# Finer-grained reloads of the gate and residual tensors in the merge phase, and a reordered ScalarE start-up sequence

A Trainium2 kernel in raw Bass, reviewed for correctness before it was run.

## The reference

~~~python
import math
import functools
import jax
import jax.numpy as jnp
from jax import lax
import numpy as np
D_MODEL = 1024
BATCH = 1
SEQ = 512
DEPTH = 1
DEC_BATCH = 8
DEC_SEQ = 8
PAST_LEN = 2048
PAGE_SIZE = 128
N_HEADS = 8
HEAD_DIM = 128
HD_ATT = N_HEADS * HEAD_DIM
ATT_SCALE = HEAD_DIM ** -0.5
N_IDX_HEADS = 8
IDX_DIM = 64
IDX_SCALE = IDX_DIM ** -0.5 * N_IDX_HEADS ** -0.5
TOPK_MAX = 256
Q_BLOCK = 32
N_BUCKETS = 32
MAX_DISTANCE = 128
CHUNK = 128
SG_GROUPS = 8
SG_GROUP_DIM = 128
D_SG = SG_GROUPS * SG_GROUP_DIM
D_FF = 2816
CONV_W = 3
EPS = 1e-6
IN_SPLIT_SIZES = (HD_ATT, HD_ATT, HD_ATT, N_IDX_HEADS * IDX_DIM, N_IDX_HEADS, IDX_DIM, D_SG, D_SG, D_MODEL, D_MODEL)
W_IN_COLS = sum(IN_SPLIT_SIZES)
kernel_name = 'hybrid_dsa_gmlp_convffn_step'
def rmsnorm(x, g):
    xf = x.astype(jnp.float32)
    y = xf * lax.rsqrt(jnp.mean(xf * xf, axis=-1, keepdims=True) + EPS)
    return (y * g.astype(jnp.float32)).astype(x.dtype)
def rel_bucket(dist):
    n = jnp.maximum(dist, 0)
    max_exact = N_BUCKETS // 2
    nf = jnp.maximum(n, max_exact).astype(jnp.float32)
    large = max_exact + (jnp.log(nf / max_exact) / math.log(MAX_DISTANCE / max_exact)
                         * (N_BUCKETS - max_exact)).astype(jnp.int32)
    return jnp.where(n < max_exact, n, jnp.minimum(large, N_BUCKETS - 1))
def project(xn, w_in):
    B, T, _ = xn.shape
    h = xn @ w_in
    offs = np.cumsum(IN_SPLIT_SIZES)[:-1].tolist()
    q, k, v, iq, iw, ik, su, sv, ga, gb = jnp.split(h, offs, axis=-1)
    return (q.reshape(B, T, N_HEADS, HEAD_DIM), k.reshape(B, T, N_HEADS, HEAD_DIM),
            v.reshape(B, T, N_HEADS, HEAD_DIM), iq.reshape(B, T, N_IDX_HEADS, IDX_DIM),
            iw, ik, su, sv, ga, gb)
def dsa_select(iq, iw, ik, q_pos, topk):
    rel = jax.nn.relu(jnp.einsum('bthd,bsd->bths', iq, ik).astype(jnp.float32))
    score = jnp.einsum('bths,bth->bts', rel, iw.astype(jnp.float32)) * IDX_SCALE
    key_pos = jnp.arange(ik.shape[1], dtype=jnp.int32)
    score = jnp.where(key_pos[None, None, :] <= q_pos[None, :, None], score, -jnp.inf)
    _, idx = lax.top_k(score, topk)
    valid = idx <= q_pos[None, :, None]
    return idx, valid
def dsa_attend(q, k_sel, v_sel, idx, valid, q_pos, rel_bias):
    B, T = q.shape[:2]
    logits = jnp.einsum('bthd,btkhd->bthk', q, k_sel).astype(jnp.float32) * ATT_SCALE
    bias = rel_bias[rel_bucket(q_pos[None, :, None] - idx)]
    logits = logits + jnp.swapaxes(bias, -1, -2).astype(jnp.float32)
    logits = jnp.where(valid[:, :, None, :], logits, -jnp.inf)
    p = jax.nn.softmax(logits, axis=-1).astype(v_sel.dtype)
    out = jnp.einsum('bthk,btkhd->bthd', p, v_sel)
    return out.reshape(B, T, HD_ATT)
def dsa_prompt(q, k, v, iq, iw, ik, rel_bias):
    B, S = q.shape[:2]
    topk = min(TOPK_MAX, S // 4)
    gather = jax.vmap(lambda rows, ids: rows[ids])
    def block(i):
        s0 = i * Q_BLOCK
        qb = lax.dynamic_slice_in_dim(q, s0, Q_BLOCK, axis=1)
        iqb = lax.dynamic_slice_in_dim(iq, s0, Q_BLOCK, axis=1)
        iwb = lax.dynamic_slice_in_dim(iw, s0, Q_BLOCK, axis=1)
        q_pos = s0 + jnp.arange(Q_BLOCK, dtype=jnp.int32)
        idx, valid = dsa_select(iqb, iwb, ik, q_pos, topk)
        return dsa_attend(qb, gather(k, idx), gather(v, idx), idx, valid, q_pos, rel_bias)
    out = lax.map(block, jnp.arange(S // Q_BLOCK, dtype=jnp.int32))
    return jnp.swapaxes(out, 0, 1).reshape(B, S, HD_ATT)
def dsa_sample(q, k, v, iq, iw, ik, cache_k, cache_v, cache_idx_k, page_table, rel_bias):
    DB, DS = q.shape[:2]
    past = page_table.shape[1] * PAGE_SIZE
    topk = min(TOPK_MAX, (past + DS) // 4)
    ik_past = cache_idx_k[page_table].reshape(DB, past, IDX_DIM)
    ik_all = jnp.concatenate([ik_past.astype(ik.dtype), ik], axis=1)
    q_pos = past + jnp.arange(DS, dtype=jnp.int32)
    idx, valid = dsa_select(iq, iw, ik_all, q_pos, topk)
    is_past = (idx < past)[..., None, None]
    pidx = jnp.minimum(idx, past - 1)
    phys = jax.vmap(lambda pt, ids: pt[ids])(page_table, pidx // PAGE_SIZE)
    slot = pidx % PAGE_SIZE
    nidx = jnp.clip(idx - past, 0, DS - 1)
    gather = jax.vmap(lambda rows, ids: rows[ids])
    k_sel = jnp.where(is_past, cache_k[phys, slot].astype(k.dtype), gather(k, nidx))
    v_sel = jnp.where(is_past, cache_v[phys, slot].astype(v.dtype), gather(v, nidx))
    return dsa_attend(q, k_sel, v_sel, idx, valid, q_pos, rel_bias)
def spatial_gating(su, sv, g, w_s, b):
    B, T, _ = su.shape
    u = jax.nn.gelu(su)
    v = rmsnorm(jax.nn.gelu(sv), g)
    n_chunks = -(-T // CHUNK)
    pad = n_chunks * CHUNK - T
    vc = jnp.pad(v, ((0, 0), (0, pad), (0, 0))).reshape(B, n_chunks, CHUNK, SG_GROUPS, SG_GROUP_DIM)
    causal = jnp.tril(jnp.ones((CHUNK, CHUNK), dtype=bool))
    w_causal = jnp.where(causal[None], w_s, 0).astype(vc.dtype)
    s = jnp.einsum('gts,bcsgd->bctgd', w_causal, vc) + b.T[:, :, None]
    s = s.reshape(B, n_chunks * CHUNK, D_SG)[:, :T]
    return u * s, v
def conv_ffn(xn, conv_state, w_up, conv_w, conv_b, w_down):
    T = xn.shape[1]
    h = xn @ w_up
    hp = jnp.concatenate([conv_state.astype(h.dtype), h], axis=1)
    c = conv_b
    for j in range(CONV_W):
        c = c + conv_w[j] * hp[:, j:j + T]
    gate, val = jnp.split(c, 2, axis=-1)
    return (jax.nn.silu(gate) * val) @ w_down, hp[:, T:]
def trunk_layer(x, conv_state, attend, norm_mix_g, w_in, sg_norm_g, sg_w_s, sg_b, w_branch_a, w_branch_b,
                w_out, norm_ffn_g, w_up, ffn_conv_w, ffn_conv_b, w_down):
    xn = rmsnorm(x, norm_mix_g)
    q, k, v, iq, iw, ik, su, sv, ga, gb = project(xn, w_in)
    o_a = attend(q, k, v, iq, iw, ik)
    o_b, sg_v = spatial_gating(su, sv, sg_norm_g, sg_w_s, sg_b)
    merged = jax.nn.sigmoid(ga) * (o_a @ w_branch_a) + jax.nn.sigmoid(gb) * (o_b @ w_branch_b)
    x = x + merged @ w_out
    h, new_conv = conv_ffn(rmsnorm(x, norm_ffn_g), conv_state, w_up, ffn_conv_w, ffn_conv_b, w_down)
    return x + h, (k, v, ik, new_conv, sg_v)
def setup_inputs(seed: int = 0) -> dict:
    key = jax.random.key(seed)
    ks = jax.random.split(key, 24)
    f32 = jnp.float32
    n_pages = PAST_LEN // PAGE_SIZE
    n_used = DEC_BATCH * n_pages
    n_phys = n_used + n_used // 4
    def nrm(k, shape, scale=1.0):
        return jax.random.normal(k, shape, f32) * scale
    page_table = jax.random.permutation(ks[6], n_phys)[:n_used].reshape(DEC_BATCH, n_pages).astype(jnp.int32)
    return {
        'x_prompt': nrm(ks[0], (BATCH, SEQ, D_MODEL)),
        'x_sample': nrm(ks[1], (DEC_BATCH, DEC_SEQ, D_MODEL)),
        'cache_k': nrm(ks[2], (DEPTH, n_phys, PAGE_SIZE, N_HEADS, HEAD_DIM)),
        'cache_v': nrm(ks[3], (DEPTH, n_phys, PAGE_SIZE, N_HEADS, HEAD_DIM)),
        'cache_idx_k': nrm(ks[4], (DEPTH, n_phys, PAGE_SIZE, IDX_DIM)),
        'state_ffn_conv': nrm(ks[5], (DEPTH, DEC_BATCH, CONV_W - 1, 2 * D_FF)),
        'page_table': page_table,
        'rel_bias': nrm(ks[7], (N_BUCKETS, N_HEADS), 0.5),
        'norm_mix_g': 1.0 + nrm(ks[8], (DEPTH, D_MODEL), 0.05),
        'w_in': nrm(ks[9], (DEPTH, D_MODEL, W_IN_COLS), D_MODEL ** -0.5),
        'sg_norm_g': 1.0 + nrm(ks[10], (DEPTH, D_SG), 0.05),
        'sg_w_s': nrm(ks[11], (DEPTH, SG_GROUPS, CHUNK, CHUNK), CHUNK ** -0.5),
        'sg_b': 1.0 + nrm(ks[12], (DEPTH, SG_GROUPS, CHUNK), 0.05),
        'w_branch_a': nrm(ks[13], (DEPTH, HD_ATT, D_MODEL), HD_ATT ** -0.5),
        'w_branch_b': nrm(ks[14], (DEPTH, D_SG, D_MODEL), D_SG ** -0.5),
        'w_out': nrm(ks[15], (DEPTH, D_MODEL, D_MODEL), D_MODEL ** -0.5),
        'norm_ffn_g': 1.0 + nrm(ks[16], (DEPTH, D_MODEL), 0.05),
        'w_up': nrm(ks[17], (DEPTH, D_MODEL, 2 * D_FF), D_MODEL ** -0.5),
        'ffn_conv_w': nrm(ks[18], (DEPTH, CONV_W, 2 * D_FF), CONV_W ** -0.5),
        'ffn_conv_b': nrm(ks[19], (DEPTH, 2 * D_FF), 0.01),
        'w_down': nrm(ks[20], (DEPTH, D_FF, D_MODEL), D_FF ** -0.5),
        'norm_final_g': 1.0 + nrm(ks[21], (D_MODEL,), 0.05),
    }
def reference(x_prompt, x_sample, cache_k, cache_v, cache_idx_k, state_ffn_conv, page_table, rel_bias,
              norm_mix_g, w_in, sg_norm_g, sg_w_s, sg_b, w_branch_a, w_branch_b, w_out, norm_ffn_g,
              w_up, ffn_conv_w, ffn_conv_b, w_down, norm_final_g):
    yp, ys = x_prompt, x_sample
    kp_l, vp_l, ikp_l, cp_l = [], [], [], []
    ks_l, vs_l, iks_l, cs_l, sgs_l = [], [], [], [], []
    for l in range(DEPTH):
        lw = (norm_mix_g[l], w_in[l], sg_norm_g[l], sg_w_s[l], sg_b[l], w_branch_a[l], w_branch_b[l],
              w_out[l], norm_ffn_g[l], w_up[l], ffn_conv_w[l], ffn_conv_b[l], w_down[l])
        attend_p = functools.partial(dsa_prompt, rel_bias=rel_bias)
        attend_s = functools.partial(dsa_sample, cache_k=cache_k[l], cache_v=cache_v[l],
                                     cache_idx_k=cache_idx_k[l], page_table=page_table, rel_bias=rel_bias)
        conv0 = jnp.zeros((yp.shape[0], CONV_W - 1, 2 * D_FF), yp.dtype)
        yp, (kp, vp, ikp, cp, _) = trunk_layer(yp, conv0, attend_p, *lw)
        ys, (k_s, v_s, ik_s, c_s, sg_s) = trunk_layer(ys, state_ffn_conv[l], attend_s, *lw)
        kp_l.append(kp); vp_l.append(vp); ikp_l.append(ikp); cp_l.append(cp)
        ks_l.append(k_s); vs_l.append(v_s); iks_l.append(ik_s); cs_l.append(c_s); sgs_l.append(sg_s)
    y_prompt = rmsnorm(yp, norm_final_g)
    y_sample = rmsnorm(ys, norm_final_g)
    return (y_prompt, y_sample,
            jnp.stack(kp_l), jnp.stack(vp_l), jnp.stack(ikp_l), jnp.stack(cp_l),
            jnp.stack(ks_l), jnp.stack(vs_l), jnp.stack(iks_l), jnp.stack(cs_l), jnp.stack(sgs_l))
_drawn_inputs = setup_inputs
def setup_inputs(seed=0):
    import zlib
    import numpy as np
    out = dict(_drawn_inputs(seed))
    spreads = {}
    factors = {'sg_b': 3.138, 'ffn_conv_b': 8.0}
    for name, (base, spread) in spreads.items():
        noise = np.random.default_rng([zlib.crc32(name.encode()), seed]).standard_normal(out[name].shape)
        drawn = base * np.exp(spread * noise) if base else spread * noise
        out[name] = jnp.asarray(drawn.astype(out[name].dtype))
    for name, factor in factors.items():
        out[name] = (out[name] * factor).astype(out[name].dtype)
    return out
~~~

## The kernel before

This version passed the check below.

Parts that the change does not touch are left out, as marked.

~~~python
import math
from contextlib import ExitStack
import numpy as np
import concourse.bass as bass
from concourse import mybir
F32 = mybir.dt.float32
F32R = mybir.dt.float32r
I32 = mybir.dt.int32
ALU = mybir.AluOpType
ACT = mybir.ActivationFunctionType
AX_X = mybir.AxisListType.X
P = 128
D = 1024
KT = D // P
TP = 512
NB_, NS = 8, 8
TS = NB_ * NS
T = TP + TS
HALF = T // 2
R = 5
H, HD = 8, 128
IDX = 64
PAGE, NPAGES = 128, 16
PAST = PAGE * NPAGES
NKEY = PAST + NS
NPG = NPAGES + 1
NCOL = NPG * PAGE
FF = 2816
FB = FF // P
TOPK_P, TOPK_S = 128, 256
EPS = 1e-6
ATT_SCALE = HD ** -0.5
IDX_SCALE = IDX ** -0.5 * 8 ** -0.5
NEG = -float(2 ** 120)
MARK = -3.4028234663852886e38
ARENA = 16512
BIASW = 384
COL = dict(q=0, k=1024, v=2048, iq=3072, iw=3584, ik=3592, su=3656, sv=4680, ga=5704, gb=6728)
SP_OFF = [0, 128, 384, 768]
SP_COLS = 1280
_CONST = [('ident', 128), ('newcausal', 8), ('newblock', 64), ('caus', 128), ('bd', 64), ('rep', 64),
          ('swap', 128), ('dup', 128), ('selp', 512), ('selT', 256), ('hmask', 8), ('bucket', BIASW)]
KEPT = 6
# ... lines 44 to 47 left out
NCONST = _at
NKEPT = sum(w for _, w in _CONST[:KEPT])
def shape_constants():
# ... lines 51 to 73 left out
    put('newcausal', np.where(t[None, :] <= np.tile(t, NB_)[:, None], 0.0, NEG))
# ... lines 75 to 79 left out
    put('rep', (t[:, None] == np.tile(t, NB_)[None, :]).astype(np.float32))
# ... lines 81 to 87 left out
def hybrid_kernel(nc, x_prompt, x_sample, cache_k, cache_v, cache_idx_k, state_ffn_conv, page_table, rel_bias,
# ... lines 89 to 93 left out
    bias_scr = nc.dram_tensor("bias_scratch", (P, H, BIASW), F32, kind="Internal").ap()
    mask_scr = nc.dram_tensor("mask_scratch", (TS, NCOL), F32, kind="Internal").ap()
    sv_scr = nc.dram_tensor("sv_scratch", (R, P, D), F32, kind="Internal").ap()
    side_scr = {k: nc.dram_tensor(f"{k}_scratch", (P, KT, T), F32, kind="Internal").ap() for k in ('ga', 'gb', 'su')}
    x_scr = [nc.dram_tensor(f"x_scratch{i}", (P, KT, T), F32, kind="Internal").ap() for i in range(2)]
# ... lines 99 to 112 left out
    single, pair = Singles(4), Pairs()
    side = ([('sv', c, r) for c in range(4) for r in range(R)] + [('ga', c) for c in range(8)]
            + [('gb', c) for c in range(8)] + [('su', c) for c in range(8)])
    SIDE_B = [(1, 1), (1, 1), (1, 1), (1, 1), (1, 2), (1, 2), (1, 2), (1, 2)]
    two, three = {7: 1, 16: 1}, {4: 1, 10: 1, 16: 1}
    SIDE_V = [two, two, two, three, two, two, three, {4: 1, 10: 1}]
# ... lines 119 to 210 left out
    for g in range(8):
        single.add('sg', g)
        single.add('sgs', g)
    for kind in ('wb', 'out'):
        for c in range(8):
            pair.add(kind, c)
# ... lines 217 to 223 left out
    for c in range(8):
        pair.add('dn', c)
    single.add('ho', 0)
    single.add('ho', 1)
# ... lines 228 to 232 left out
    NW, NH = 3, 2
# ... lines 234 to 245 left out
    for k in ('v', 'sv'):
        for i in range(4):
            add_chunk((k, i), 1, (k, i, R - 1))
    for k in ('ga', 'gb', 'su', 'wa', 'wb', 'out'):
        for i in range(4):
            add_chunk((k, i), 1, (k, 2 * i + 1))
    for f in range(FB):
        add_chunk(('up', f), 2, ('up', f, 1))
    DOWN = [(0, 0), (1, 0), (0, 1), (1, 1)] + [(c, kh) for c in range(2, 8) for kh in range(2)]
    for c, kh in DOWN:
        add_chunk(('dn', c, kh), 1, ('dn', c))
    ctx = ExitStack()
    with ctx:
# ... lines 259 to 262 left out
        BLK = KT * T
# ... lines 264 to 278 left out
        ST = at("ST", o_st, 120)
        VT = at("VT", o_vt, 200)
        ones = at("ones", o_ones, P)
        PTAB = at("PTAB", o_ptab, NB_ * NPAGES, I32, 1)
        CST = at("CST", o_cst, NCONST)
        NBr = blocks(at("NBr", o_nbr, 272)[:, :], 2)
        W = [at(f"W{i}", o_w + 2048 * i, 2048) for i in range(NW)]
        WL = [at(f"WL{i}", o_w + 2048 * i, 2048, F32R) for i in range(NW)]
        WH = [at(f"WH{i}", o_wh + 2048 * i, 2048, F32R) for i in range(NH)]
        R1 = at("R1", o_r1, 9728)
        R2 = at("R2", o_r2, 4608)
        SR = at("SR", o_sr, NCOL)
        R3 = at("R3", o_r3, 7424)
        RB = at("RB", o_rb, 2048)
        IKWT = blocks(at("IKWT", o_ikw, 360)[:, :], 5)
        IWS = blocks(at("IWS", o_ikw + 360, 40)[:, :], 5)
        class Act:
            def __init__(self, name, hi, lo, n=KT):
                self.whole = blocks(at(name, lo, n * T)[:, :], n)
                self.hi = blocks(at(name + "_hi", hi, n * T, F32R)[:, :], n)
# ... lines 299 to 303 left out
            def whole_block(self, k):
                return self.whole[:, k, :]
        xn1 = Act("xn1", o_xh, o_xl)
        xn2 = Act("xn2", o_xl, o_x)
        oa = Act("oa", o_r1, o_x)
        ob = Act("ob", o_r1, o_r2)
        mg = Act("mg", o_x, o_r3 + 4608)
        GAT = blocks(at("GAT", o_xl, BLK)[:, :], KT)
        GBT = blocks(at("GBT", o_xh, BLK)[:, :], KT)
        xT0 = blocks(at("xT0", o_x, BLK)[:, :], KT)
        xT1 = blocks(at("xT1", o_xh, BLK)[:, :], KT)
        xT2 = blocks(at("xT2", o_xl, BLK)[:, :], KT)
        SQ = [blocks(at(f"SQ{i}", o, BLK)[:, :], KT) for i, o in enumerate((o_xh, o_r1, o_x))]
        YN = SQ[2]
        xT = [xT0, xT1, xT2]
        oaT, obT, mT = oa.whole, ob.whole, mg.whole
        NG = 18
        GA = [[at(f"G{i}{s}", o, 2 * T * n, d) for i, (o, n) in enumerate(((o_r1, NG), (o_xh, FB - NG)))]
              for s, d in (("", F32), ("_hilo", F32R))]
        o_conv = o_r1 + 2 * T * NG
        CV = at("CV", o_conv, 4752)
        RSF = at("RSF", o_conv + 4752, T)
        STH = at("STH", o_tmp, 1496)
        STG = at("STG", o_tmp, 2 * T)
# ... lines 328 to 338 left out
        XL = blocks(R1[:, 0:5120], 5)
        BV = blocks(R1[:, 5120:8192], H)
        RBB = blocks(R1[0:32, 8192:9216], H)
        VR = blocks(R1[:, 9216:9472], 2)
        RBT = R1[0:32, 9472:9480]
        iqT = blocks(R2[:, 0:2304], 4)
        IKW = R2[:, 2304:2880]
        IKPAD = blocks(R2[:, 2880:3904], 2)
        MS = R3[:, 0:SP_COLS]
        IQB = blocks(R3[:, 1280:1792], 4)
        IQSW = blocks(R3[:, 1792:2048], 4)
        IKN = [R3[:, 2048 + 512 * i:2560 + 512 * i].rearrange("p (j a d) -> p j a d", j=4, a=2) for i in range(4)]
        IKT = [R3[:, 4096 + 512 * i:4608 + 512 * i] for i in range(2)]
        RL = [R3[:, 5120 + 512 * i:5632 + 512 * i] for i in range(2)]
        RL2 = [R3[:, 6144 + 512 * i:6656 + 512 * i] for i in range(2)]
        SWM = blocks(R3[:, 7168:7424], 4)
        IKNEW = blocks(ST[:, 0:32], 4)
        RLN = ST[:, 32:64]
        TMP32 = blocks(ST[:, 64:96], 4)
        IWC = ST[:, 96:100]
# ... lines 359 to 361 left out
        RS = [SR[:, 0:T], RSF[:, :], RSF[:, :]]
        S = SR[0:TS, :]
        BT = blocks(RB[:, 0:2048], H)
        qT = blocks(R2[:, :], H)
        V = blocks(R1[:, 0:4096], 4)
        kT = blocks(R1[:, 4096:8704], H)
        Vn = R1[:, 8704:9728]
        MB = R3[:, 1280:2560]
        L = [R3[:, 2560 + 1280 * i:3840 + 1280 * i] for i in range(2)]
        PT = blocks(R3[:, 5120:7168], 4)
        KO = [R3[:, 5120 + 1024 * i:6144 + 1024 * i] for i in range(2)]
        ring = [R1[:, 1024 * i:1024 * i + 1024] for i in range(8)]
        LS = blocks(R2[:, 0:2 * NCOL], 2)
        OS = [blocks(R2[:, 256 * i:256 * i + 256], 2) for i in range(2)]
        MG = SR
        QN = blocks(R1[:, 8192:8704], H)
        NBd = [R2[:, 4352:4608], at("NBd1", o_ikw, 256)[:, :]]
        PTs = R3[:, 0:2 * NCOL].rearrange("p (g k c) -> p g k c", g=2, k=NPG)
        QZ = R3[:, 4352:6400].rearrange("p (h b c) -> p h b c", h=H, b=8)
        kTn = blocks(R3[:, 6400:7424], H)
        KTb = [blocks(RB[:, 1024 * i:1024 * i + 1024], H) for i in range(2)]
        SV = blocks(R1[:, 4608:9728], 5)
        SG = R3[:, 0:1024]
        SB = blocks(R3[:, 1024:2048], 8)
        WS = blocks(R3[:, 2048:3072], 8)
        WT = blocks(R3[:, 3072:4096], 8)
        BD = blocks(R3[0:TS, 4096:4608], 8)
        TMPS = [SR[:, 576 * i:576 * i + 576] for i in range(2)]
        JUNK = SR[:, 1152:2176]
        HPb = [[CV[:, 594 * (2 * i + k):594 * (2 * i + k) + 594] for k in range(2)] for i in range(2)]
        CB = [[CV[:, 2376 + 592 * (2 * i + k):2968 + 592 * (2 * i + k)] for k in range(2)] for i in range(2)]
        SRAW = blocks(R1[:, 5760:6528], 6)
        STT_ = STH[:, 0:704]
        HCP = STH[:, 704:792]
        HCS = STH[:, 792:1496]
        CO = blocks(RB[:, 0:896], 7)
        YO = blocks(R1[:, 0:1024 * R], R)
        MX = [ST[:, 24 + 16 * i:28 + 16 * i] for i in range(2)]
        NM = [ST[:, 28 + 16 * i:32 + 16 * i] for i in range(2)]
        SU = [ST[:, 32 + 16 * i:36 + 16 * i] for i in range(2)]
        RC = [ST[:, 36 + 16 * i:40 + 16 * i] for i in range(2)]
        SS = ST[:, 60:65]
        EARLY = ST[:, 112:114]
        PS = ctx.enter_context(nc.psum_tensor("PS", [P, 8, 512], F32))
        sems = {}
        def S_(name):
            if name not in sems:
                sems[name] = ctx.enter_context(nc.semaphore(name))
# ... lines 410 to 451 left out
        def chunk_used(e, n):
            name, last_tile = chunk_list[n]
            if name[0] == 'dn' and name[2] == 0:
                e.wait_ge(S_("down_halves"), name[1] + 1)
            else:
# ... lines 457 to 475 left out
        def chunk_words(name):
            return {'ikw': 72 * KT, 'dn': 11 * P}.get(name[0], 256 * KT)
        POOL_SPLITS = ('k', 'v', 'sv')
        low_count, counts = {}, [0, 0]
# ... lines 480 to 490 left out
        def split_after(split):
            first, seen = {}, set()
            for n, (name, tile) in enumerate(chunk_list):
                kind = name[0]
                if kind == 'dn':
                    continue
                elif kind in ('v', 'sv'):
# ... lines 498 to 519 left out
        def _(sp):
            w_in_v = w_in[0].rearrange("(k p) n -> p k n", p=P)
            def load_chunk(name):
                n = chunks[name][0]
                slot = n % NW
                if n >= NW:
                    chunk_used(sp, n - NW)
                kind, i = name[0], (name[1] if len(name) > 1 else 0)
                dst = blocks(W[slot][:, :], KT)
                if kind in ('iq', 'q', 'k', 'v', 'sv', 'su', 'gb', 'ga'):
                    c = COL[kind] + 256 * i
                    sp.dma_start(dst, w_in_v[:, :, c:c + 256]).then_inc(weights_in[slot], 16)
                elif kind == 'ikw':
                    d = W[slot][:, 0:576].rearrange("p (k c) -> p k c", k=KT)
                    sp.dma_start(d[:, :, 0:64], w_in_v[:, :, COL['ik']:COL['ik'] + 64]).then_inc(weights_in[slot], 16)
                    sp.dma_start(d[:, :, 64:72], w_in_v[:, :, COL['iw']:COL['iw'] + 8]).then_inc(weights_in[slot], 16)
                elif kind in ('wb', 'wa', 'out'):
                    m = {'wb': w_branch_b, 'wa': w_branch_a, 'out': w_out}[kind]
                    sp.dma_start(dst, m[0].rearrange("(k p) n -> p k n", p=P)[:, :, 256 * i:256 * i + 256])\
                        .then_inc(weights_in[slot], 16)
# ... lines 540 to 562 left out
            for name in (('iq', 0), ('iq', 1), ('ikw',)):
                load_chunk(name)
            sp.wait_ge(S_("table_in"), 16)
            for s in range(16):
                if s >= 4:
                    for name in {4: [('q', 0), ('q', 1), ('q', 2)], 8: [('q', 3)], 12: [('k', 0)]}.get(s, ()):
                        load_chunk(name)
                    filled(sp, 't', s - 4)
                idx_pages(sp, s, 0)
                if s == 7:
                    for r in range(R):
                        for q in range(2):
                            drained(sp, 'x', r, q)
                    sp.dma_start(x_scr[0], xT0).then_inc(S_("x_out"), 16)
            for k in ('k', 'v', 'sv'):
                for i in range(4):
                    if (k, i) != ('k', 0) and (k, i) != ('sv', 3):
                        load_chunk((k, i))
            def side_loads(*place):
                for tile in side_at.get(place, ()):
                    name = next_chunk(tile)
                    if name:
                        load_chunk(name)
            for h in range(H):
                for i in range(2):
# ... lines 588 to 601 left out
            sp.dma_start(mask_scr, S).then_inc(S_("mask_out"), 16)
            sp.wait_ge(S_("mask_out"), 16)
            for j in range(4):
                sp.dma_start(MG[32 * j:32 * j + 32, :], mask_scr[0:32, :]).then_inc(S_("mask_in0"), 16)
            for seq in range(4, 8):
                load_page(seq)
            for G in range(2):
                for n in range(64):
                    load_page(128 * G + n + 8)
                side_loads('softmax', G, 0)
                side_loads('softmax', G, 1)
                for b in range(4):
                    for kp in range(NPG):
                        if kp < NPAGES:
                            load_page(128 * G + 64 + 16 * b + kp + 8)
                        side_loads('V', G, b, kp)
            side_loads('end')
            filled(sp, *side[-1])
            for i in range(2):
                sp.wait_ge(S_(f"side_stored{i}"), 16 * len(side) // 2)
            sp.dma_start(GAT, side_scr['ga']).then_inc(S_("ga_back"), 16)
            sp.dma_start(GBT, side_scr['gb']).then_inc(S_("gb_back"), 16)
            filled(sp, 'ot', 1, 3, 1)
            sp.dma_start(SV[:, 0:4, :], sv_scr[0:4].rearrange("r p c -> p r c")).then_inc(S_("sv_back"), 16)
            sp.dma_start(SV[0:TS, 4, :], sv_scr[4, 0:TS, :]).then_inc(S_("sv_back"), 16)
            sp.dma_start(SG, bass.AP(sg_norm_g.tensor, 0, [[0, P], [1, 1024]])).then_inc(S_("sg_in"), 16)
            sp.dma_start(SB, bass.AP(sg_b.tensor, 0, [[0, P], [1, 1024]]).rearrange("p (g t) -> p g t", g=8))\
                .then_inc(S_("sg_in"), 16)
            sp.dma_start(WS, sg_w_s[0].rearrange("g t s -> t g s")).then_inc(S_("ws_in"), 16)
            sp.dma_start(obT, side_scr['su']).then_inc(S_("su_back"), 16)
            load_chunk(('wa', 3))
            for i in range(4):
                load_chunk(('wb', i))
            load_chunk(('out', 0))
            load_chunk(('out', 1))
            for c in (6, 7):
                drained(sp, 'wb', c)
            sp.dma_start(xT1, x_scr[0]).then_inc(S_("x_back"), 16)
            filled(sp, 'wb', 7)
            raw = state_ffn_conv[0].rearrange("b w (f c) -> (b w f) c", c=P)
            sp.dma_start(SRAW[:, 0:5, :], raw[0:640, :].rearrange("(r p) c -> p r c", p=P)).then_inc(S_("state_in"), 16)
            sp.dma_start(SRAW[0:64, 5, :], raw[640:704, :]).then_inc(S_("state_in"), 16)
            for i in (2, 3):
                load_chunk(('out', i))
            for f in range(FB):
                load_chunk(('up', f))
                if f == 2:
                    drained(sp, 'out', 7)
                    drained(sp, 'out', 6)
                    sp.dma_start(x_scr[1], xT1).then_inc(S_("x_out"), 16)
            for c, kh in DOWN[:2]:
                load_chunk(('dn', c, kh))
            filled(sp, 'up', FB - 1, 1)
            sp.dma_start(xT2, x_scr[1]).then_inc(S_("x_back"), 16)
            for c, kh in DOWN[2:]:
                load_chunk(('dn', c, kh))
            sp.wait_ge(S_("conv_rows"), 1)
            filled(sp, 'ho', 1)
            drained(sp, 'ho', 1)
            sp.dma_start(conv_prompt[0].rearrange("o w (f c) -> (o w f) c", c=P), CO[0:88, 0, :])\
                .then_inc(S_("stored_sp"), 16)
            cs = conv_sample[0].rearrange("b w (f c) -> (b w f) c", c=P)
            sp.dma_start(cs[0:640, :].rearrange("(r p) c -> p r c", p=P), CO[:, 1:6, :]).then_inc(S_("stored_sp"), 16)
            sp.dma_start(cs[640:704, :], CO[0:64, 6, :]).then_inc(S_("stored_sp"), 16)
            for r in range(R):
                drained(sp, 'y', r, 0)
                drained(sp, 'y', r, 1)
                dst = y_prompt[0, P * r:P * r + P, :] if r < 4 else y_sample.rearrange("b s d -> (b s) d")
                sp.dma_start(dst, YO[0:width(r), r, :]).then_inc(S_("y_stored"), 16)
            sp.wait_ge(S_("stored_sp"), 48)
            sp.wait_ge(S_("y_stored"), 16 * R)
        @block.gpsimd
        def _(pool):
            steps = [0]
# ... lines 676 to 787 left out
            for c in range(8):
                drained(pool, 'wb', c)
                pool.tensor_tensor(mT[:, c, :], mT[:, c, :], TMPS[c % 2], ALU.add)\
                    .then_inc(S_("merged"), 1)
# ... lines 792 to 825 left out
        def _(pe):
            def done(ins, *n):
                ins.then_inc(single_filled if n in single.slots else pair_filled[pair.slots[n][0]], 1)
            def split(name, width, nk=KT):
                n = chunks[name][0]
                pe.wait_ge(*low_count[name])
# ... lines 832 to 837 left out
            def project3(name, wts, cols, x, ready=None):
                claim(pe, *name)
                m = cols.stop - cols.start
                for a in range(2):
                    for k in range(KT):
                        if ready and a == 0:
                            ready(k)
                        last = products(ptile(*name)[0:m, a, :], wts, cols, x, k, k,
                                        slice(HALF * a, HALF * a + HALF), k == 0, k == KT - 1)
                done(last, *name)
            def column(c):
                return slice(P * (c % 2), P * (c % 2) + P)
            def rms_sum(i, k):
# ... lines 851 to 856 left out
                for a in range(2):
                    if k == 0:
                        claim(pe, 'rms', i, a)
                    last = pe.matmul(bank('rms', i, a)[:, 0:HALF], ones[:, :], SQ[i][:, k, HALF * a:HALF * a + HALF],
                                     start=(k == 0), stop=(k == KT - 1))
                    if k == KT - 1:
                        done(last, 'rms', i, a)
            def row_tile(kind, c, r):
                hi, lo = split((kind, c), 256)
                claim(pe, kind, c, r)
                out, t = pbank(kind, c, r)[0:width(r), 0, 0:256], slice(P * r, P * r + width(r))
                for k in range(KT):
                    pe.matmul(out, xn1.hi_block(k)[:, t], hi[:, k, :], start=(k == 0), stop=False)
                    pe.matmul(out, xn1.hi_block(k)[:, t], lo[:, k, :], start=False, stop=False)
                    last = pe.matmul(out, xn1.lo_block(k)[:, t], hi[:, k, :], start=False, stop=(k == KT - 1))
                done(last, kind, c, r)
            def column_tile(kind, c):
                project3((kind, c), split((kind, c // 2), 256), column(c), xn1)
            def sides(*place):
                for tile in side_at.get(place, ()):
# ... lines 877 to 891 left out
            pe.wait_ge(S_("ones_set"), 1)
            for k in range(KT):
                rms_sum(0, k)
            pe.wait_ge(S_("rbb_set"), 1)
# ... lines 896 to 900 left out
            for m in range(4):
                project3(('iq', m), split(('iq', m // 2), 256), column(m), xn1,
                         (lambda k: pe.wait_ge(S_("xn_ready"), k + 1)) if m == 0 else None)
            project3(('ikw',), split(('ikw',), 72), slice(0, 72), xn1)
            drained(pe, 'iq', 3)
            claim(pe, 'iqsw')
# ... lines 907 to 1108 left out
            for c in range(8):
                project3(('wb', c), split(('wb', c // 2), 256), column(c), ob,
                         (lambda k: pe.wait_ge(S_("ob_split"), k + 1)) if c == 0 else None)
            for c in range(8):
# ... lines 1113 to 1130 left out
            def down(c, kh):
                hi, lo = split(('dn', c, kh), P, 11)
                if kh == 0:
                    claim(pe, 'dn', c)
                for a in range(2):
                    out, t = ptile('dn', c)[:, a, :], slice(HALF * a, HALF * a + HALF)
                    for k in range(11):
                        n = 11 * kh + k
# ... lines 1139 to 1145 left out
                else:
                    done(last, 'dn', c)
            for c, kh in DOWN:
                down(c, kh)
# ... lines 1150 to 1161 left out
            for q in range(2):
                pe.wait_ge(S_("xn_whole"), 20 + 4 * q)
                for r in range(R):
                    claim(pe, 'y', r, q)
# ... lines 1166 to 1170 left out
        def _(act):
            def split_high(*name):
                n, value = chunks[name]
                act.wait_ge(weights_in[n % NW], value)
                if n >= NH:
                    chunk_used(act, n - NH)
# ... lines 1177 to 1182 left out
            def root(i):
                drained(act, 'rms', i, 0)
                drained(act, 'rms', i, 1)
                act.activation(RS[i], RS[i], ACT.Sqrt).then_inc(S_("rms_root"), 1)
            def high(x, k, ready, value, signal):
                act.wait_ge(S_(ready), value)
                act.activation(x.hi_block(k), x.whole_block(k), ACT.Copy).then_inc(S_(signal), 1)
            after = split_after(split_high)
            def side_tile(*tile):
# ... lines 1192 to 1201 left out
                else:
                    dst, src, out = halves(stage[i % 2]), ptile(*tile), side_scr[kind][:, c, :]
                act.activation(dst, src, ACT.Sigmoid if kind in ('ga', 'gb') else ACT.Gelu_apprx_tanh)\
                    .then_inc(drains(*tile), 1)
                drained(act, *tile)
                act.dma_start(out, dst if kind == 'sv' else stage[i % 2]).then_inc(S_(f"side_stored{i % 2}"), 16)
            def sides(*place):
                for tile in side_at.get(place, ()):
                    side_tile(*tile)
            def query(c):
                after('q', c)
                filled(act, 'q', c)
                act.activation(halves(qT[:, c, :]), ptile('q', c), ACT.Copy, scale=ATT_SCALE).then_inc(drains('q', c), 1)
            for r in range(R):
                filled(act, 'x', r, 0)
                act.activation(xT0[:, 0:4, P * r:P * r + width(r)], blocks(bank('x', r, 0), 4)[:, :, 0:width(r)],
                               ACT.Copy).then_inc(drains('x', r, 0), 1)
            drained(act, 'x', R - 1, 0)
            for k in range(4):
                square(0, None, k)
            split_high('iq', 0)
            root(0)
            for h in range(H):
                high(xn1, h, "xn_whole", h + 1, "xn_high")
                filled(act, 'bias', h)
                act.activation(BV[:, h, :], bank('bias', h)[:, 0:BIASW], ACT.Copy).then_inc(drains('bias', h), 1)
            for m in range(4):
                after('iq', m)
                filled(act, 'iq', m)
                act.activation(halves(iqT[:, m, :]), ptile('iq', m), ACT.Copy).then_inc(drains('iq', m), 1)
            after('ikw')
            filled(act, 'ikw')
            act.activation(halves(IKW[0:72, :]), ptile('ikw')[0:72], ACT.Copy).then_inc(drains('ikw'), 1)
            k = 0
            for r in range(1, 4):
                for h in range(H):
                    filled(act, 'ps', r, h)
                    if k >= 2:
                        act.wait_ge(S_("relu_used"), k - 1)
                    act.activation(RL[k % 2][:, 0:P * (r + 1)], bank('ps', r, h)[:, 0:P * (r + 1)], ACT.Relu)\
                        .then_inc(drains('ps', r, h), 1)
                    k += 1
            for s in range(18):
                if s < 16:
                    filled(act, 't', s)
                    if s >= 2:
                        filled(act, 's1', s - 2)
# ... lines 1249 to 1347 left out
            for g in range(8):
                high(ob, g, "ob_whole", g + 1, "ob_high")
            for c in range(8):
                after('wb', c)
                high(mg, c, "merged", c + 1, "mg_high")
            for c in range(8):
                after('out', c)
                square(1, 'out', c)
            root(1)
            for k in range(KT):
                high(xn2, k, "xn_whole", 8 + k + 1, "xn_high")
            def gated_high(f):
                act.wait_ge(S_("act_whole"), f + 1)
                act.activation(gated(f, 0), gated_whole(f), ACT.Copy).then_inc(S_("act_high"), 1)
            for f in range(FB):
# ... lines 1363 to 1382 left out
                act.activation(CB[f % 2][0], CB[f % 2][0], ACT.Silu).then_inc(S_("silu_done"), 1)
            split_high('dn', *DOWN[1])
            gated_high(FB - 1)
            for i in (2, 3):
                split_high('dn', *DOWN[i])
            for c in range(8):
                for i in down_splits(c):
                    split_high('dn', *DOWN[i])
                square(2, 'dn', c)
            root(2)
            for r in range(R):
# ... lines 1394 to 1397 left out
        def _(dve):
            steps = [0]
            def link(ins):
                steps[0] += 1
                ins.then_inc(S_("dve_step"), 1)
                dve.wait_ge(S_("dve_step"), steps[0])
            def low(x, k, ready, value, signal):
                dve.wait_ge(S_(ready), value)
                dve.tensor_tensor(x.lo_block(k), x.whole_block(k), x.hi_block(k).bitcast(F32), ALU.subtract)\
                    .then_inc(S_(signal), 1)
# ... lines 1408 to 1412 left out
            def normalise(i, gcol):
# ... lines 1414 to 1419 left out
                def whole(k):
                    dst = YN if i == 2 else (xn1, xn2)[i].whole
                    dve.scalar_tensor_tensor(dst[:, k, :], xT[i][:, k, :], VT[:, gcol + k:gcol + k + 1], RS[i],
                                             ALU.mult, ALU.mult).then_inc(S_("xn_whole"), 1)
                for k in range(KT):
                    whole(k)
                    if i < 2 and k:
                        low((xn1, xn2)[i], k - 1, "xn_high", 8 * i + k, "xn_ready")
                if i < 2:
                    low((xn1, xn2)[i], KT - 1, "xn_high", 8 * i + KT, "xn_ready")
            for r in range(R):
                filled(dve, 'x', r, 1)
# ... lines 1432 to 1582 left out
                for q in range(5):
                    filled(dve, 'st', G, 1, q)
                    m = 4 if q < 4 else 1
                    dve.tensor_copy(PTs[:, 1, 4 * q:4 * q + m, :], blocks(bank('st', G, 1, q), 4)[:, 0:m, :])\
                        .then_inc(drains('st', G, 1, q), 1)
                for b in range(4):
                    for kp in range(NPAGES):
                        splits('V', G, b, kp)
                    filled(dve, 'o', G, b)
                    if b >= 2:
                        filled(dve, 'ot', G, b - 2, 1)
                    for g in range(2):
                        last = dve.tensor_scalar(OS[b % 2][:, g, :], pbank('o', G, b)[:, g, 0:HD], RC[0][:, g:g + 1],
                                                 None, ALU.mult)
                    last.then_inc(drains('o', G, b), 1)
                    splits('V', G, b, NPAGES)
            for k in range(8):
                low(oa, k, "oa_high", k + 1, "oa_split")
            splits('end')
            link(dve.memset(SS, 1.0))
            dve.wait_ge(S_("ga_back"), 16)
            for c in range(8):
                after('wa', c)
                filled(dve, 'wa', c)
                dve.tensor_tensor(halves(mT[:, c, :]), halves(GAT[:, c, :]), ptile('wa', c), ALU.mult)\
                    .then_inc(drains('wa', c), 1)
                if c == 0:
                    dve.wait_ge(S_("sv_back"), 32)
                if c < R:
                    w = width(c)
                    link(dve.tensor_tensor_reduce(out=JUNK[0:w], in0=SV[0:w, c, :], in1=SV[0:w, c, :], scale=1.0,
                                                  scalar=0.0, op0=ALU.mult, op1=ALU.add, accum_out=SS[0:w, c:c + 1]))
                if c == R - 1:
                    dve.tensor_scalar(SS, SS, 1.0 / D, EPS, ALU.mult, ALU.add).then_inc(S_("sv_mean"), 1)
                if c == R:
                    dve.wait_ge(S_("sv_root"), 1)
                    dve.wait_ge(S_("sg_in"), 32)
                    link(dve.reciprocal(SS, SS))
                    for r in range(R):
                        w = width(r)
                        last = dve.scalar_tensor_tensor(SV[0:w, r, :], SV[0:w, r, :], SS[0:w, r:r + 1], SG[0:w, :],
                                                        ALU.mult, ALU.mult)
                    last.then_inc(S_("sv_normed"), 1)
            for q in range(2):
# ... lines 1627 to 1641 left out
                                  SB[:, g, None, :].broadcast_to([P, 4, P]), ALU.add).then_inc(drains('sg', g), 1)
                filled(dve, 'sgs', g)
                dve.tensor_tensor(blocks(TMPS[g % 2][:, TP:T], 8), blocks(bank('sgs', g)[:, 0:TS], 8),
                                  SB[:, g, None, 0:8].broadcast_to([P, 8, 8]), ALU.add).then_inc(drains('sgs', g), 1)
                if g:
                    low(ob, g - 1, "ob_high", g, "ob_split")
            low(ob, 7, "ob_high", 8, "ob_split")
            dve.wait_ge(S_("gb_back"), 16)
            for c in range(8):
                after('wb', c)
                filled(dve, 'wb', c)
                if c >= 2:
                    dve.wait_ge(S_("merged"), c - 1)
                else:
                    dve.wait_ge(S_("ob_whole"), 8)
                dve.tensor_tensor(halves(TMPS[c % 2]), halves(GBT[:, c, :]), ptile('wb', c), ALU.mult)\
                    .then_inc(drains('wb', c), 1)
                if c:
                    low(mg, c - 1, "mg_high", c, "mg_split")
            low(mg, 7, "mg_high", 8, "mg_split")
            def residual(kind, x, value, c):
                filled(dve, kind, c)
                dve.wait_ge(S_("x_back"), value)
                dve.tensor_tensor(halves(x[:, c, :]), halves(x[:, c, :]), ptile(kind, c), ALU.add)\
                    .then_inc(drains(kind, c), 1)
            for c in range(8):
                after('out', c)
                residual('out', xT1, 16, c)
                if c == 0:
                    for q in range(2):
                        filled(dve, 'state', q)
                        n = 512 if q == 0 else 192
                        dve.tensor_copy(STT_[:, 512 * q:512 * q + n], bank('state', q)[:, 0:n])\
                            .then_inc(drains('state', q), 1)
            normalise(1, 8)
            def gated_low(f):
                dve.wait_ge(S_("act_high"), f + 1)
                dve.tensor_tensor(gated(f, 1), gated_whole(f), gated(f, 0).bitcast(F32), ALU.subtract)\
                    .then_inc(S_("act_ready"), 1)
            for f in range(FB):
                for k in range(2):
                    after('up', f, k)
                    fb = FB * k + f
                    hp, cb = HPb[f % 2][k], CB[f % 2][k]
                    dve.wait_ge(S_("tap2_done"), 2 * f + k + 1)
                    link(dve.scalar_tensor_tensor(cb, hp[:, 1:593], VT[:, 68 + fb:69 + fb], cb, ALU.mult, ALU.add))
                    dve.scalar_tensor_tensor(cb, hp[:, 0:592], VT[:, 24 + fb:25 + fb], cb, ALU.mult, ALU.add)\
                        .then_inc(S_("taps_done"), 1)
                dve.wait_ge(S_("silu_done"), f + 1)
                dve.wait_ge(S_("taps_done"), 2 * f + 2)
                if f == NG:
                    dve.wait_ge(S_("x_out"), 32)
                a, (cg, cv) = gated_whole(f), CB[f % 2]
                dve.tensor_tensor(a[:, 0:TP], cg[:, 0:TP], cv[:, 0:TP], ALU.mult)
                dve.tensor_tensor(blocks(a[:, TP:T], 8), window(cg), window(cv), ALU.mult).then_inc(S_("act_whole"), 1)
                if f:
                    gated_low(f - 1)
            split_low(dve, 'dn', *DOWN[1])
            gated_low(FB - 1)
            for i in (2, 3):
                split_low(dve, 'dn', *DOWN[i])
            for c in range(8):
                for i in down_splits(c):
                    split_low(dve, 'dn', *DOWN[i])
                residual('dn', xT2, 32, c)
                if c == 1:
                    for q in range(2):
                        filled(dve, 'ho', q)
                        if q == 0:
                            dve.tensor_copy(CO[0:88, 0, :], bank('ho', 0)[0:88, 0:128])
                            dve.tensor_copy(CO[:, 1:4, :], blocks(bank('ho', 0)[:, 128:512], 3)).then_inc(drains('ho', 0), 1)
                        else:
                            dve.tensor_copy(CO[:, 4:6, :], blocks(bank('ho', 1)[:, 0:256], 2))
                            dve.tensor_copy(CO[0:64, 6, :], bank('ho', 1)[0:64, 256:384]).then_inc(drains('ho', 1), 1)
            normalise(2, 16)
            for r in range(R):
                filled(dve, 'y', r, 1)
                dve.tensor_copy(YO[0:width(r), r, 512:1024], bank('y', r, 1)[0:width(r)])\
                    .then_inc(drains('y', r, 1), 1)
def window(c):
    return bass.AP(c.tensor, c.offset + 514, [c.ap[0], [10, 8], [1, 8]])
_INS = ['x_prompt', 'x_sample', 'cache_k', 'cache_v', 'cache_idx_k', 'state_ffn_conv', 'page_table', 'rel_bias',
        'norm_mix_g', 'w_in', 'sg_norm_g', 'sg_w_s', 'sg_b', 'w_branch_a', 'w_branch_b', 'w_out', 'norm_ffn_g',
        'w_up', 'ffn_conv_w', 'ffn_conv_b', 'w_down', 'norm_final_g']
_OUTS = [(1, TP, D), (NB_, NS, D), (1, 1, TP, H, HD), (1, 1, TP, H, HD), (1, 1, TP, IDX), (1, 1, 2, 2 * FF),
         (1, NB_, NS, H, HD), (1, NB_, NS, H, HD), (1, NB_, NS, IDX), (1, NB_, 2, 2 * FF), (1, NB_, NS, D)]
def kernel(**inputs):
# ... lines 1729 to 1732 left out
    for name in _INS:
        a = np.ascontiguousarray(inputs[name])
        arrays[f"in_{name}"] = a
        args.append(nc.dram_tensor(f"in_{name}", a.shape, mybir.dt.from_np(a.dtype), kind="ExternalInput").ap())
    c = shape_constants()
    arrays["in_consts"] = c
    args.append(nc.dram_tensor("in_consts", c.shape, F32, kind="ExternalInput").ap())
    for i, shape in enumerate(_OUTS):
        args.append(nc.dram_tensor(f"out_{i}", shape, F32, kind="ExternalOutput").ap())
# ... lines 1742 to 1745 left out
~~~

## The change

The change shortens waits at two phase boundaries. The reload of the `ga` gate and the reload of the saved input `x` are each cut into four two-block DMAs with a semaphore each, so VectorE can begin on the first blocks while later ones are still arriving. Each piece of `x` is fetched as soon as the two `gb` blocks it overwrites have been consumed. At the start, ScalarE empties all the bias tiles before it rounds the normalised input, so the bias copies no longer sit behind the normalisation.

~~~diff
--- before.py
+++ after.py
@@ -618,9 +618,11 @@
             side_loads('end')
             filled(sp, *side[-1])
             for i in range(2):
                 sp.wait_ge(S_(f"side_stored{i}"), 16 * len(side) // 2)
-            sp.dma_start(GAT, side_scr['ga']).then_inc(S_("ga_back"), 16)
+            for i in range(4):
+                sp.dma_start(GAT[:, 2 * i:2 * i + 2, :], side_scr['ga'][:, 2 * i:2 * i + 2, :])\
+                    .then_inc(S_(f"ga_back{i}"), 16)
             sp.dma_start(GBT, side_scr['gb']).then_inc(S_("gb_back"), 16)
             filled(sp, 'ot', 1, 3, 1)
             sp.dma_start(SV[:, 0:4, :], sv_scr[0:4].rearrange("r p c -> p r c")).then_inc(S_("sv_back"), 16)
             sp.dma_start(SV[0:TS, 4, :], sv_scr[4, 0:TS, :]).then_inc(S_("sv_back"), 16)
@@ -631,13 +633,15 @@
             sp.dma_start(obT, side_scr['su']).then_inc(S_("su_back"), 16)
             load_chunk(('wa', 3))
             for i in range(4):
                 load_chunk(('wb', i))
-            load_chunk(('out', 0))
-            load_chunk(('out', 1))
-            for c in (6, 7):
-                drained(sp, 'wb', c)
-            sp.dma_start(xT1, x_scr[0]).then_inc(S_("x_back"), 16)
+            for i in range(4):
+                drained(sp, 'wb', 2 * i)
+                drained(sp, 'wb', 2 * i + 1)
+                sp.dma_start(xT1[:, 2 * i:2 * i + 2, :], x_scr[0][:, 2 * i:2 * i + 2, :])\
+                    .then_inc(S_(f"x_back{i}"), 16)
+                if i < 2:
+                    load_chunk(('out', i))
             filled(sp, 'wb', 7)
             raw = state_ffn_conv[0].rearrange("b w (f c) -> (b w f) c", c=P)
             sp.dma_start(SRAW[:, 0:5, :], raw[0:640, :].rearrange("(r p) c -> p r c", p=P)).then_inc(S_("state_in"), 16)
             sp.dma_start(SRAW[0:64, 5, :], raw[640:704, :]).then_inc(S_("state_in"), 16)
@@ -651,9 +655,9 @@
                     sp.dma_start(x_scr[1], xT1).then_inc(S_("x_out"), 16)
             for c, kh in DOWN[:2]:
                 load_chunk(('dn', c, kh))
             filled(sp, 'up', FB - 1, 1)
-            sp.dma_start(xT2, x_scr[1]).then_inc(S_("x_back"), 16)
+            sp.dma_start(xT2, x_scr[1]).then_inc(S_("x_back_ffn"), 16)
             for c, kh in DOWN[2:]:
                 load_chunk(('dn', c, kh))
             sp.wait_ge(S_("conv_rows"), 1)
             filled(sp, 'ho', 1)
@@ -1221,11 +1225,12 @@
                 square(0, None, k)
             split_high('iq', 0)
             root(0)
             for h in range(H):
-                high(xn1, h, "xn_whole", h + 1, "xn_high")
                 filled(act, 'bias', h)
                 act.activation(BV[:, h, :], bank('bias', h)[:, 0:BIASW], ACT.Copy).then_inc(drains('bias', h), 1)
+            for k in range(KT):
+                high(xn1, k, "xn_whole", k + 1, "xn_high")
             for m in range(4):
                 after('iq', m)
                 filled(act, 'iq', m)
                 act.activation(halves(iqT[:, m, :]), ptile('iq', m), ACT.Copy).then_inc(drains('iq', m), 1)
@@ -1599,11 +1604,11 @@
             for k in range(8):
                 low(oa, k, "oa_high", k + 1, "oa_split")
             splits('end')
             link(dve.memset(SS, 1.0))
-            dve.wait_ge(S_("ga_back"), 16)
             for c in range(8):
                 after('wa', c)
+                dve.wait_ge(S_(f"ga_back{c // 2}"), 16)
                 filled(dve, 'wa', c)
                 dve.tensor_tensor(halves(mT[:, c, :]), halves(GAT[:, c, :]), ptile('wa', c), ALU.mult)\
                     .then_inc(drains('wa', c), 1)
                 if c == 0:
@@ -1658,16 +1663,16 @@
                     .then_inc(drains('wb', c), 1)
                 if c:
                     low(mg, c - 1, "mg_high", c, "mg_split")
             low(mg, 7, "mg_high", 8, "mg_split")
-            def residual(kind, x, value, c):
+            def residual(kind, x, back, c):
                 filled(dve, kind, c)
-                dve.wait_ge(S_("x_back"), value)
+                dve.wait_ge(S_(back), 16)
                 dve.tensor_tensor(halves(x[:, c, :]), halves(x[:, c, :]), ptile(kind, c), ALU.add)\
                     .then_inc(drains(kind, c), 1)
             for c in range(8):
                 after('out', c)
-                residual('out', xT1, 16, c)
+                residual('out', xT1, f"x_back{c // 2}", c)
                 if c == 0:
                     for q in range(2):
                         filled(dve, 'state', q)
                         n = 512 if q == 0 else 192
@@ -1702,9 +1707,9 @@
                 split_low(dve, 'dn', *DOWN[i])
             for c in range(8):
                 for i in down_splits(c):
                     split_low(dve, 'dn', *DOWN[i])
-                residual('dn', xT2, 32, c)
+                residual('dn', xT2, "x_back_ffn", c)
                 if c == 1:
                     for q in range(2):
                         filled(dve, 'ho', q)
                         if q == 0:
~~~

## The check

The check is the build for the chip, then a run in the instruction-level simulator with its race detector on. The run must end, and the outputs must be finite and agree with the reference within bounds. The ways it can end:

A. it passes
B. a data race: two accesses to the same memory (SBUF, PSUM or DRAM) that nothing orders, a PSUM bank conflict among them
C. a semaphore race: a wait that different increments can meet, or an increment or clear that is not ordered with a wait and can change what the wait sees
D. deadlock or hang: instructions wait on each other for ever, whether the build finds the cycle, the simulator stops, or the run times out
E. NaN or inf turns up in an output or on the way
F. wrong values: finite, but they differ from the reference by more than the check allows
G. a read of memory that was never written or still holds another tile's data, or an access out of bounds
H. the build refuses the kernel: no space, an operand or instruction that the hardware rules do not allow, or a check of the builder such as low-precision accumulation
I. the chip stops the program with an error

## The review, before the run

**`xT1` over `GBT` (most risk).** Both views start at `o_xh` with the same block layout, so piece i of the reload overwrites exactly `GBT[:, 2*i:2*i+2, :]`.
- The only visible reader of `GBT[:, c, :]` is VectorE's multiply, and that instruction carries `.then_inc(drains('wb', c), 1)`.
- SP waits `drained(sp, 'wb', 2 * i)` and `drained(sp, 'wb', 2 * i + 1)` before it issues piece i. Both overwritten blocks have been read, whichever PSUM slot each tile used.
- The earlier write of `GBT` is ordered too: VectorE waits `gb_back` before the first multiply.
- PE does not read this region here. `ob` lies at `o_r1` and `o_r2`, and `mg` at `o_x` and `o_r3 + 4608`.

**`x_scr[0]` read earlier.** Its write (`x_out`) dates from the key-page phase. The space of `xT0` has since become the whole and low half of `oa`, so that write must already have been ordered before attention's output was written there. Moving the read from after `wb` 7 to after `wb` 1 stays far behind that point.

**SP order and deadlock (least trust).** `out` 0 and `out` 1 now load behind new drain waits.
- With three W slots, the load of `out` 0 already waited for `wb` 1's last tile (`wb`,3), and `out` 1 for (`wb`,5).
- The high split of `out` 0 uses one of two WH slots, so it waits for chunk `wb` 2, whose last tile is (`wb`,5). With four single banks the other four make two pair slots, so filling `wb` 5 needs `wb` 3 drained.
- The new condition for `out` 0 is `wb` 0 and 1 drained, which is weaker.
- The high split of `out` 1 needs `wb` 7 filled, hence `wb` 5 drained. The new condition is `wb` 2 and 3 drained, again weaker.
- All `wb` chunks are loaded before the first new wait. `out` 2 and 3 still follow the drains of `wb` 6 and 7. No new cycle appears.

**Counts for `x_back`.** Each of `x_back0` to `x_back3` receives 16 once, and `residual` waits 16 on `x_back{c // 2}` for c = 0..7. The `dn` call waits 16 on `x_back_ffn`, raised once by the `xT2` load. The two `residual` calls were the visible consumers of the old name, and both are changed. VectorE's update of block c and DMA pieces still in flight touch disjoint blocks. The `x_scr[1]` store still waits for `out` 6 and 7 drained.

**`GAT`.** Four DMAs cover blocks 0–7 once, with 16 on each semaphore. VectorE waits `ga_back{c // 2}` before it reads block c, and all four are waited by c = 6. The stores to `side_scr['ga']` are awaited through both `side_stored` semaphores first. The wait now comes after `after('wa', c)`, which only splits weights. The `mT` write over old attention buffers is still guarded by `filled(dve, 'wa', c)`, and PE reaches that tile after all its attention reads.

**ScalarE start.** The bias copies now precede every `high(xn1, ...)`.
- PE issues the bias matmuls after `rbb_set` and before any `xn_ready` wait, so they need nothing from `xn_high`. The old order already needed bias 0 filled after a single `high`, so `rbb_set` cannot depend on the end of normalisation.
- Bias 4–7 need the slots of bias 0–3, which ScalarE now frees with no wait on VectorE.
- VectorE stops at `low(0)` on `xn_high` until ScalarE finishes the bias copies, then runs on.
- `BV` (`R1[:, 5120:8192]`) is disjoint from `XL`, `RBB`, `VR` and `RBT`, so earlier writes there hit nothing live.
- `xn1.hi` over `SQ[0]` is still behind `xn_whole`, hence behind the RMS matmuls. `H` equals `KT`, so the counts to 8 are unchanged.

**Other points.** Slices and shapes match on both sides of each DMA. Seven semaphores are added, against the 256 on the core, of which some are reserved; the omitted code hides the total. No arithmetic or dtype changes.

Chances: A 90%, B 3%, C 1%, D 3%, E 0.5%, F 0.5%, G 0.5%, H 1%, I 0.5%.

Forecast: A

## The result

The version passed the check.

## Which parts matter

Each of these was run through the same check:

- the change without its part at lines 622 to 622 (from `sp.dma_start(GAT, side_scr['ga']).then_inc(S_("ga_back"), 16)`) of the kernel before: deadlocked ("DeadlockException: Deadlock detected! / simulate(): machine quiescent with 43 timeline(s) still parked — deadlock: /   core 0 I-14726: parked on DeviceAcquire { device: Engine { engine: PE, component: WAIT_STAGE }, role: OTHER, parts: DeviceParts { mask: 65535, mode: 0 } }")
- the change without its part at lines 635 to 639 (from `load_chunk(('out', 0))`) of the kernel before: deadlocked ("DeadlockException: Deadlock detected! / simulate(): machine quiescent with 46 timeline(s) still parked — deadlock: /   core 0 I-15617: parked on DeviceAcquire { device: Engine { engine: PE, component: WAIT_STAGE }, role: OTHER, parts: DeviceParts { mask: 65535, mode: 0 } }")
- the change without its part at lines 655 to 1228 (from `sp.dma_start(xT2, x_scr[1]).then_inc(S_("x_back"), 16)`) of the kernel before: deadlocked ("DeadlockException: Deadlock detected! / simulate(): machine quiescent with 44 timeline(s) still parked — deadlock: /   core 0 I-18422: parked on DeviceAcquire { device: Engine { engine: PE, component: WAIT_STAGE }, role: OTHER, parts: DeviceParts { mask: 65535, mode: 0 } }")

## Why

The run ended with no race reported, and outputs agreed within bounds. What holds each risky place up is below.

**`xT1` over `GBT`.** Both views are `blocks(at(..., o_xh, BLK)[:, :], KT)`, so piece i lands on `GBT` blocks 2i and 2i+1. Their visible reader is VectorE's multiply of `halves(GBT[:, c, :])`, which ends in `.then_inc(drains('wb', c), 1)`. SP waits `drained(sp, 'wb', 2 * i)` and `drained(sp, 'wb', 2 * i + 1)` before issuing the piece. Issuing piece i one pair of drains too early would let the DMA overwrite gate blocks not yet multiplied: a race or wrong merged values (not run).

**SP's new order.** On SP the code order is now: drains of `wb` 0 and 1, piece 0, `out` 0, drains of `wb` 2 and 3, piece 1, `out` 1, then pieces 2 and 3.
- With `NW` = 3, loading `out` 0 already waited on the chunk of `wb` 2 and 3. Claiming the tile of `wb` 3 needs `wb` 1 drained if there are two pair slots.
- Loading `out` 1 already waited on the chunk of `wb` 4 and 5, and so on `wb` 3 drained.
- So, with two pair slots, the drains put in front of the two loads were already implied. The slot classes are not printed, but the run ended, which settles that no cycle arises here.
- Moving both `out` loads behind the drains of `wb` 6 and 7 would tie weights to the last merge tiles (not run).

**Names and counts.** `ga_back0` to `ga_back3`, `x_back0` to `x_back3` and `x_back_ffn` each rise by 16 once, and every wait on them is for 16. The three runs with a part left out decide that producer and consumer had to change together:
- With the old `GAT` line, SP raises only `ga_back`. Later in the kernel's flow VectorE, at c = 0 of the `wa` loop, waits on `ga_back0`, which nothing raises.
- With the old `xT1` reload, SP raises only `x_back`. VectorE at c = 0 of the `out` loop waits on `x_back0`, which nothing raises.
- With the old `xT2` line, SP raises `x_back` after the last `up` tile. VectorE in `residual('dn', xT2, "x_back_ffn", c)` waits on a name nothing raises.

All three messages name a parked PE instruction. PE produces tiles that VectorE must drain before slots come free, so a parked PE fits as the downstream victim. The printed text does not give the loop trip.

**Disjoint pieces.** While VectorE updates block c in place, later pieces of `xT1` may still be landing, but in other blocks. Updating a block before the semaphore of its own piece has been waited for would have allowed a read of a piece in flight (not run).

**ScalarE start.** PE's bias matmuls are in lines left out, by all signs those between the `rbb_set` wait and the first wait on `xn_ready`; that the run ended shows that they do not sit behind a wait on `xn_ready`. ScalarE now takes all eight bias tiles, then runs `high(xn1, k, ...)`. VectorE stops in its first `low` on `xn_high` until ScalarE's first `high`, and the waits put in front of that `high` are on PE's bias tiles. `H` and `KT` are both 8, so later counts on `xn_high` keep their meaning.

**Not settled.** The third left-out part spans lines 655 to 1228, so it reverts the ScalarE reorder together with the semaphore name. It says nothing about the reorder alone. No run tests the drain waits or the place of the `out` loads separately, and nothing shows whether the change is faster.

## On a chip

Nothing shown ran on a chip, so DMA completion order and the timing gain remain open there. The code gives each reload piece its own semaphore and waits for its full 16. By the Trainium skill's page "DMA: Bandwidth & Descriptors", that full count is what means all the data has landed, so the ordering argument does not lean on the pieces finishing in order.

## The review in hindsight

The forecast of A was right. The deciding step was matching each reload piece to the blocks it overwrites and to the drains before it: "Both overwritten blocks have been read, whichever PSUM slot each tile used." The second deciding step was comparing the new drain waits with what the loads of `out` 0 and `out` 1 already required. Finding them weaker, on the inference that there are two pair slots, left little of the deadlock suspicion; the slot code was not seen, and the run settled it.

The count of increments against waits was also the right check. By the code, each of the three runs with a part left out has a semaphore name that is waited on and never raised, though the printed messages do not name it, and the review had paired each name with its single raise.

One small imprecision: "Seven semaphores are added" is the net figure. Nine new names appear and two old ones go. It does not affect the conclusion.

## What to carry to other kernels

When one transfer is cut into pieces with a semaphore each, list every old wait on the old name and check that each new name is raised to the count that every wait on it asks for; every run here with one side left unchanged deadlocked. Give pieces in flight together separate semaphores when each piece is waited for on its own, because the Trainium skill's DMA page shows that a later transfer's early increments can satisfy a wait meant for an earlier one. When a piece overwrites a buffer still being consumed, match its block range to the signals of exactly the readers of those blocks. When waits are added in front of loads, compare them with what those loads already waited for.
